# A change to a kernel

A Trainium2 kernel in raw Bass. Each change is traced through the code before it is run; then its result is given, and at the end why.

## The inputs

From the reference program:

~~~python
D_MODEL = 2048
BATCH = 1
SEQ = 256
DEPTH = 2
MEM_LEN = 256
HEAD_DIM = 128
MIX_W = D_MODEL
MEM_HEADS = 4
MEM_W = MEM_HEADS * HEAD_DIM
POOL_W = MIX_W - MEM_W
POOL_WINDOWS = (2, 4, 8, 16)
POOL_GROUPS = len(POOL_WINDOWS)
POOL_GC = POOL_W // POOL_GROUPS
NSA_W = MIX_W - MEM_W
NSA_HEADS = NSA_W // HEAD_DIM
NSA_KV_HEADS = 4
NSA_GROUP = NSA_HEADS // NSA_KV_HEADS
NSA_KV_W = NSA_KV_HEADS * HEAD_DIM
CMP_LEN = 32
CMP_STRIDE = 16
CMP_HID = 256
SEL_LEN = 64
SEL_TOPK = 16
WINDOW = 512
Q_CHUNK = 32
ROT_DIM = HEAD_DIM // 4
ROPE_THETA = 500000.0
NORM_EPS = 1e-6
FORCE_SCORE = 1e4
NEG_INF = -1e30
DEPTH_2 = 1
CHUNK = 64
Q_BLOCK = 128
HEAD_DIM_2 = 64
N_HEADS_DIFF = D_MODEL // (4 * HEAD_DIM_2)
N_HEADS_SB = D_MODEL // (4 * HEAD_DIM_2)
N_HEADS_CH = D_MODEL // (4 * HEAD_DIM_2)
DIFF_WIDTH = N_HEADS_DIFF * 2 * HEAD_DIM_2
SB_WIDTH = N_HEADS_SB * HEAD_DIM_2
CH_WIDTH = N_HEADS_CH * HEAD_DIM_2
MIX_WIDTH = DIFF_WIDTH + SB_WIDTH + CH_WIDTH
LEFT_CHUNKS = 8
def setup_inputs(seed=0):
    out = dict(first_inputs(seed))
    for name, value in second_inputs(seed + 1).items():
        if name != "x":
            out[name + "_2"] = value
    return out
def setup_inputs(seed=0):
    import zlib
    import numpy as np
    out = dict(_drawn_inputs(seed))
    spreads = {}
    factors = {'mem_norm_g': 8.0,
     'kv_norm_g': 5.76,
     'lambda_q2_2': 8.0,
     'lambda_k2_2': 7.136,
     'diff_subln_2': 2.77,
     'sb_norm_2': 2.828,
     'ch_norm_2': 2.772,
     'conv_b_2': 7.008,
     'cmp_pe': 5.885,
     'lambda_q1_2': 64.0,
     'lambda_k1_2': 8.0,
     'ffn_norm_2': 3.381}
    for name, (base, spread) in spreads.items():
        noise = np.random.default_rng([zlib.crc32(name.encode()), seed]).standard_normal(out[name].shape)
        drawn = base * np.exp(spread * noise) if base else spread * noise
        out[name] = jnp.asarray(drawn.astype(out[name].dtype))
    for name, factor in factors.items():
        out[name] = (out[name] * factor).astype(out[name].dtype)
    return out
~~~

## The kernel

This version passes the check below. Parts that the changes do not touch are left out, as marked.

~~~python
from contextlib import ExitStack
import math
import numpy as np
import concourse.bass as bass
from concourse import mybir
F32 = mybir.dt.float32
F32R = mybir.dt.float32r
I32 = mybir.dt.int32
BF16 = mybir.dt.bfloat16
ALU = mybir.AluOpType
ACT = mybir.ActivationFunctionType
AX = mybir.AxisListType
D = 2048
# ... lines 14 to 17 left out
NR = 3
UWP = UW + 64
SHIFT = 8
# ... lines 21 to 51 left out
        which = 1 if n in ("blk", "tri", "sbn") else 2 if n == "dd" else 0
# ... lines 53 to 79 left out
EPV = (1e-6, 1e-5, 1e-12)
# ... lines 81 to 99 left out
    for _ in range(2):
# ... lines 101 to 114 left out
    def wait_ge(self, name, value):
        if self.met.get(name, 0) < value:
            self.e.wait_ge(self.sems[name], value)
            self.met[name] = value
# ... lines 119 to 133 left out
    for _ in range(n):
        yield
    yield from steps
class Plan:
    def __init__(self, A):
        self.A = A
        self.units, self.end, self.bank, self.out, self.half, self.zb = [], {}, {}, {}, {}, []
# ... lines 141 to 143 left out
    def unit(self, ap, n, shift=0):
        self.units.append((ap, n, shift))
# ... lines 146 to 149 left out
        self.end[tile] = len(self.units)
# ... lines 151 to 192 left out
    def down(self, hv):
# ... lines 194 to 215 left out
def plan(A):
    P = Plan(A)
# ... lines 218 to 242 left out
    P.between = P.compress()
# ... lines 244 to 251 left out
    for _ in P.between:
# ... lines 253 to 277 left out
    for hv in range(2):
# ... lines 279 to 285 left out
        P.down(hv)
    return P
class Memory:
    def __init__(self, nc, ctx):
        def alloc(stack, name, shape, dt=F32):
            return stack.enter_context(nc.sbuf_tensor("s_" + name, shape, dt))
# ... lines 292 to 294 left out
        slots = fix("w", [128, NR, 2 * UWP], F32R)
        self.W = slots[:, :, :].rearrange("p r (s c) -> p r s c", s=2)
        self.GW = slots[:, :, 0:KT * 72].rearrange("p r (k c) -> p r k c", k=KT)
        self.WH, self.WL = self.W[:, :, 0, :], self.W[:, :, 1, :]
        self.X = fix("x", [128, KT, T])
# ... lines 300 to 311 left out
        self.EPS = fix("eps", [128, 4])
# ... lines 313 to 322 left out
        self.PSS = ctx.enter_context(nc.psum_tensor("pss", [128, 2, 512], F32))
# ... lines 324 to 343 left out
        self.TM = alloc(l00, "tm", [128, 2, D])
# ... lines 345 to 358 left out
        self.VCMP = alloc(l1, "vcmp", [128, 4, 128])
# ... lines 360 to 370 left out
        self.PCS = alloc(l1p, "pcs", [128, 2, 3, 4, 32])
# ... lines 372 to 397 left out
        ff = ExitStack()
        self.HID = alloc(ff, "hid", [128, 2, 22, T], F32R)
        self.GG = [alloc(ff, f"gg{i}", [128, T]) for i in range(2)]
        self.CV = [alloc(ff, f"cv{i}", [128, T]) for i in range(2)]
        self.UU = [alloc(ff, f"uu{i}", [128, T]) for i in range(2)]
        self.HH = [alloc(ff, f"hh{i}", [128, T]) for i in range(2)]
# ... lines 404 to 410 stand in the diff
        ff.close()
        all_.close()
    def con(self, n, w, rows=128):
        return self.C[0:rows, CON[n]:CON[n] + w]
    def con2(self, n, w):
# ... lines 416 to 422 left out
    def weights(self, c, part, n, shift):
        if n == KT * 36:
            return self.gate_weights(c % NR)[:, :, 36 * part:36 * part + 36]
        return self.W[:, c % NR, part, shift:shift + n]
    def staged(self, c, n):
        s = self.ST[:, c % NS, 0:n]
        return s.rearrange("p (k c) -> p k c", k=KT) if n == KT * 36 else s
    def hid(self, part):
        return self.HT[:, part, :, :].rearrange("p a (h n) -> p a h n", h=4)[:, :, :, 0:16]
    def product(self, bank):
# ... lines 433 to 438 stand in the diff
    return slice(512 * n, 512 * n + 512)
def both(R):
    return lambda k: (R[:, 0, k, :], R[:, :, k, :], R[:, 1, k, :])
def tensor_program(e, S, P, M):
# ... lines 443 to 445 left out
    def vacant(*banks):
        for b in banks:
            if b in held:
                w.wait_ge(*held[b])
    def unit():
        done[0] += 1
        side.tick()
    def three(o, wh, wl, x, first, last):
        xh, xl = x
        e.matmul(o, wh, xh, start=first, stop=False)
        e.matmul(o, wh, xl, start=False, stop=False)
        return e.matmul(o, wl, xh, start=False, stop=last)
    def ready(name, base=0):
        return lambda k: w.wait_ge(name + "l", base + k + 1)
    def b_unit(o, nk, k0, first, last, x, ready, mw=128):
        c = done[0]
        r = c % NR
        if c:
            w.wait_ge("wl", c + 1)
        for kk in range(nk):
            ws = slice(kk * mw, kk * mw + mw)
            ready(k0 + kk)
            xh, xx, _ = x(k0 + kk)
            begin, end = first and kk == 0, last and kk == nk - 1
            e.matmul(o, M.WH[:, r, ws], xx, start=begin, stop=False)
            m = e.matmul(o[:, T:2 * T], M.WL[:, r, ws], xh, start=False, stop=end)
        m.then_inc(S["units"], 1)
    def tile(t, x, ready, sizes=(8, 8), k0=0, mw=128):
        bank = P.bank[t]
        vacant(bank)
        held[bank] = P.out[t]
        k = k0
        for n, nk in enumerate(sizes):
            b_unit(M.product(bank)[0:mw, :], nk, k, n == 0, n == len(sizes) - 1, x, ready, mw)
            k += nk
            if n == len(sizes) - 1:
                assert done[0] + 1 == P.end[t], t
            unit()
    def group(tiles, x, ready, hook=None):
        for u in range(8):
            c = done[0]
            r = c % NR
# ... lines 488 to 493 left out
            else:
                steps = [(kk, p, 4 * kk + p) for p in (2, 3, 0, 1) for kk in range(2)]
            for k, p, n in steps:
                ws = slice(128 * n, 128 * n + 128)
                if k == 0:
                    vacant(P.bank[tiles[p]])
# ... lines 500 to 503 left out
                xh, xx, _ = x(k)
                if c == 0:
                    w.wait_ge("wh" if n >= 4 else "wh_a", 1)
                e.matmul(o[:, :], M.WH[:, r, ws], xx, start=k == 0, stop=False)
                if c == 0:
                    w.wait_ge("wl" if n >= 4 else "wl_a", 1)
                m = e.matmul(o[:, T:2 * T], M.WL[:, r, ws], xh, start=False, stop=k == 15)
# ... lines 511 to 513 left out
            unit()
    def pair(t, x, ready):
        banks = [P.bank[t, i] for i in range(2)]
        vacant(banks[0])
        for u in range(8):
            c = done[0]
            r = c % NR
            w.wait_ge("wl", c + 1)
            steps = [(kk, i) for i in range(2) for kk in range(2)] if u in (0, 7) else [(kk, i) for kk in range(2) for i in range(2)]
            for n, (kk, i) in enumerate(steps):
                if u == 0 and n == 2:
                    vacant(banks[1])
                k = 2 * u + kk
                ready(k)
                xh, _, xl = x(k)
                ts, ws = slice(128 * i, 128 * i + 128), slice(SHIFT + 512 * kk, SHIFT + 512 * kk + 512)
                o = M.product(banks[i])
                e.matmul(o[:, :], xh[:, ts], M.WH[:, r, ws], start=(k == 0), stop=False)
                e.matmul(o[:, :], xh[:, ts], M.WL[:, r, ws], start=False, stop=False)
                m = e.matmul(o[:, :], xl[:, ts], M.WH[:, r, ws], start=False, stop=(k == 15))
# ... lines 534 to 536 left out
            unit()
# ... lines 538 to 546 left out
    def down(hv):
        x, there = both(M.HID), ready("hid", 22 * hv)
        def products(n, u, r, steps):
            for kk, t in steps:
                k = 2 * u + kk
                there(k)
                xh, _, xl = x(k)
                ts, ws = slice(128 * t, 128 * t + 128), slice(SHIFT + 512 * kk, SHIFT + 512 * kk + 512)
                o = down_bank(M, n, t)
                e.matmul(o, xh[:, ts], M.WH[:, r, ws], start=(k == 0), stop=False)
                e.matmul(o, xh[:, ts], M.WL[:, r, ws], start=False, stop=False)
                m = e.matmul(o, xl[:, ts], M.WH[:, r, ws], start=False, stop=(k == 21))
# ... lines 559 to 564 stand in the diff
                held["st"[n % 2], t] = ("added", 2 * (4 * hv + n) + t + 1)
            apart = 8 if hv and n == 3 else 11
            for u in range(apart):
                w.wait_ge("wl", done[0] + 1)
                products(n, u, done[0] % NR, [(kk, t) for kk in range(2) for t in range(2)]).then_inc(S["units"], 1)
                unit()
            c = done[0]
# ... lines 572 to 580 stand in the diff
                for _ in range(4):
                    yield
                vacant(("t", t))
                w.wait_ge(*P.out["wo2", 4 * q + 3])
                for j in range(4):
                    m = e.transpose(M.PST[:, t, 128 * j:128 * j + 128], M.X[:, 4 * q + j, 128 * t:128 * t + 128], ident)
                m.then_inc(S["flip"], 1)
                held["t", t] = ("flat", 2 * q + t + 1)
    def norm_rows(n, parts):
        i = NORM[n]
        vacant(("o", i % 2))
# ... lines 592 to 595 left out
    def norm_cols(n, parts):
        i = NORM[n]
        vacant(("o", i % 2))
# ... lines 599 to 603 left out
    def transposes(n, srcs, pieces):
        vacant(("t", 0), ("t", 1))
# ... lines 606 to 610 left out
    def token_rows(n, ticks):
        for _ in range(ticks):
            yield
        i = NORM[n]
        vacant(("o", i % 2))
# ... lines 616 to 621 left out
    def lam():
        for _ in range(14):
            yield
        vacant(("o", 0))
# ... lines 626 to 628 left out
    def mem_head(l, j):
# ... lines 630 to 632 left out
        vacant(("s", j % 2))
# ... lines 634 to 637 left out
        for t in range(2):
            m = e.matmul(M.PSS[:, j % 2, t * T:t * T + T], q[:, j, t * 128:t * 128 + 128], mk[:, j, :], start=True, stop=True)
        m.then_inc(S["at_s"], 1)
        held["s", j % 2] = ("at_ex", n + 1)
        for _ in range(4):
# ... lines 643 to 649 left out
        vacant(("o", j % 2))
# ... lines 651 to 654 left out
    def pool_group(g):
        for i in range(3):
            tile(("z", 3 * g + i), H0, ready("h0"))
        for a, nt in ((0, 2), (2, 1)):
            c = done[0]
            r = c % NR
            w.wait_ge("wl", c + 1)
            w.wait_ge("rpl", g + 1)
            for i in range(a, a + nt):
                bank = ("t", 0) if i == 2 else ("o", i)
                o = M.PST[:, 0, 0:T] if i == 2 else M.PSO[i][:, 0:T]
                vacant(bank)
                for k in range(3):
                    ws = slice(((i - a) * 3 + k) * 128, ((i - a) * 3 + k + 1) * 128)
                    m = three(o, M.WH[:, r, ws], M.WL[:, r, ws], (M.RP[g % 2][:, 0, k, :], M.RP[g % 2][:, 1, k, :]), k == 0, k == 2)
# ... lines 670 to 675 left out
            unit()
# ... lines 677 to 679 left out
    def compress():
        for v in range(2):
            for _ in range(3 if v == 0 else 0):
                yield
            vacant(("t", 0))
            for m in range(8):
                c = done[0]
                r = c % NR
# ... lines 688 to 690 left out
                for i in range(4):
                    ws = slice(i * 256, i * 256 + 256)
                    x = e.matmul(M.PST[:, 0, :], zb[:, i, :], M.W[:, r, :, ws], start=(m == 0 and i == 0), stop=(m == 7 and i == 3))
# ... lines 694 to 700 left out
            vacant(("s", 0))
# ... lines 702 to 713 left out
            for k in range(2):
                ws = slice(k * 128, k * 128 + 128)
# ... lines 716 to 748 left out
        for _ in range(8):
# ... lines 750 to 772 left out
    def nsa_head(h):
# ... lines 774 to 785 left out
        for _ in range(4):
# ... lines 787 to 803 left out
        e.matmul(ob[:, 0:T], M.VCMP[:, g, :], M.PCT[:, rr, :], start=False, stop=True).then_inc(S["at_o"], 1)
# ... lines 805 to 827 left out
        for _ in range(5 if p == 3 else 4):
# ... lines 829 to 865 left out
        for _ in range(7):
# ... lines 867 to 907 left out
        for _ in range(5):
# ... lines 909 to 1013 left out
    for hv in range(2):
# ... lines 1015 to 1024 left out
def scalar_program(e, S, P, M):
    w, side, done = Waits(e, S), Side(), [0]
    def split():
# ... lines 1028 to 1031 left out
        _, n, shift = P.units[c]
        w.wait_ge(f"st{c % NS}", 16 * (c // NS + 1))
        if c >= NR:
            w.wait_ge("units", c - NR + 1)
        e.activation(M.weights(c, 0, n, shift), M.staged(c, n), ACT.Copy).then_inc(S["wh"], 1)
    def nxt(n=1):
        for _ in range(n):
# ... lines 1039 to 1042 left out
    def high(R, j, src, gain, name):
        e.activation(R[:, 0, j, :], src, ACT.Copy, scale=gain).then_inc(S[name + "h"], 1)
    def rsqrt(n, dst, src, eps):
        i = NORM[n]
        w.wait_ge("nr_mm", i + 1)
        e.activation(dst, src, ACT.Ln, scale=1.0 / D, bias=M.EPS[:, eps:eps + 1]).then_inc(S["nr_act"], 1)
        w.wait_ge("nr_act", 2 * i + 1)
        e.activation(dst, dst, ACT.Exp, scale=-0.5).then_inc(S["nr_act"], 1)
# ... lines 1051 to 1054 left out
    def v_tile(t, dst, rc):
        w.wait_ge("units", P.end[t, 1])
        e.activation(dst, M.product(P.bank[t, 1])[:, :], ACT.Copy, scale=M.RC[rc][:, 1:2]).then_inc(S["out_act"], 1)
# ... lines 1058 to 1074 left out
    def first(half):
        done[0], ws = 1, slice(512 * half, 512 * half + 512)
        w.wait_ge(("st_a", "st0")[half], 16)
        e.activation(M.WH[:, 0, ws], M.ST[:, 0, ws], ACT.Copy).then_inc(S[("wh_a", "wh")[half]], 1)
# ... lines 1079 to 1085 left out
    def token_norm(n, rc, ticks):
        i = NORM[n]
        for _ in range(ticks):
# ... lines 1089 to 1101 left out
        e.activation(M.RC[rc][:, :], M.CSM[:, i, :], ACT.Ln, scale=1.0 / D, bias=M.EPS[:, 0:1]).then_inc(S["nr_act"], 1)
        w.wait_ge("nr_act", 2 * i + 1)
        e.activation(M.RC[rc][:, :], M.RC[rc][:, :], ACT.Exp, scale=-0.5).then_inc(S["nr_act"], 1)
        for _ in range(4):
# ... lines 1106 to 1108 left out
    def x_high():
        w.wait_ge("units", P.end[("mv", 0), 1])
# ... lines 1111 to 1114 left out
    def setup():
        for _ in range(6):
# ... lines 1117 to 1119 left out
        for _ in range(6):
# ... lines 1121 to 1127 left out
        e.activation(M.LV[:, 0:2], M.PSO[0][:, 0:2], ACT.Exp).then_inc(S["lam_act"], 1)
    def mem_head(l, j):
# ... lines 1130 to 1137 left out
        for i in range(2):
            x = e.activation(src[:, i * T:i * T + T], M.PSS[:, j % 2, i * T:i * T + T], ACT.Exp,
                             bias=sv[:, 4 + i:5 + i], accum_out=sv[:, 8 + i:9 + i])
        x.then_inc(S["at_ex"], 1)
        for _ in range(3):
# ... lines 1143 to 1150 left out
    def rp_split(g):
        w.wait_ge("win", g + 1)
        if g >= 2:
            w.wait_ge("units", P.end["wp", 3 * g - 4])
# ... lines 1155 to 1176 left out
    def compress():
        def zb(v, m):
            Z = (M.KC, M.VC)[v]
            w.wait_ge("zz", 3)
# ... lines 1181 to 1194 left out
        for v in range(2):
# ... lines 1196 to 1206 left out
            e.activation(M.ET[v][:, 0:128], M.PSS[:, 0, 0:128], ACT.Tanh, scale=0.5).then_inc(S["hct_a"], 1)
# ... lines 1208 to 1212 left out
            w.wait_ge("zz", 4)
            if v:
                w.wait_ge("units", P.end["cw2", 0])
# ... lines 1216 to 1222 left out
    def gates():
        yield
        w.wait_ge("gt_mm", 1)
        e.activation(M.GT[:, :, :].rearrange("p t c -> p (t c)"), M.PSO[1][:, 0:72], ACT.Exp, scale=-1.0).then_inc(S["gt_act"], 1)
# ... lines 1227 to 1249 left out
        for _ in range(3):
# ... lines 1251 to 1254 left out
        for _ in range(3):
# ... lines 1256 to 1263 left out
    def square(n):
# ... lines 1265 to 1269 left out
        e.activation(M.ZT[n % 2][:, :], M.PSO[n % 2][:, 0:T], ACT.Square).then_inc(S["hn_sq"], 1)
# ... lines 1271 to 1274 left out
    def head_rsqrt(n, dim, eps):
# ... lines 1276 to 1279 left out
        e.activation(r, M.PSO[n % 2][:, T:2 * T], ACT.Ln, scale=1.0 / dim, bias=M.EPS[:, eps:eps + 1]).then_inc(S["hn_act"], 1)
        w.wait_ge("hn_act", 2 * n + 1)
        e.activation(r, r, ACT.Exp, scale=-0.5).then_inc(S["hn_act"], 1)
    def ch_pair(p):
# ... lines 1284 to 1286 left out
        for t, (a, b) in enumerate(CSEG):
            for i in range(2):
                k = 2 * t + i
                x = e.activation(sc[:, i, a:b], sc[:, i, a:b], ACT.Exp, bias=sv[:, 4 + k:5 + k], accum_out=sv[:, 8 + k:9 + k])
        x.then_inc(S["l2_ex"], 1)
        for _ in range(4 if p == 3 else 3):
# ... lines 1293 to 1305 left out
    def sb_pair(p):
# ... lines 1307 to 1316 left out
        e.activation(sc[:, :, :], sc[:, :, :], ACT.Exp, scale=-1.0).then_inc(S["sb_act"], 1)
        yield
        w.wait_ge("sb_act", 4 * p + 2)
        e.activation(sc[:, :, :], sc[:, :, :], ACT.Ln, bias=1.0).then_inc(S["sb_act"], 1)
# ... lines 1321 to 1329 left out
        e.activation(s2[:, :, :], s2[:, :, :], ACT.Exp).then_inc(S["sb_exp"], 1)
# ... lines 1331 to 1338 left out
    def diff_head(h):
# ... lines 1340 to 1345 left out
        for t, (a, b) in enumerate(CSEG):
            for i in range(2):
                k = 2 * t + i
                x = e.activation(sc[:, i, a:b], M.PSS[:, i, a:b], ACT.Exp, bias=sv[:, 4 + k:5 + k], accum_out=sv[:, 8 + k:9 + k])
        x.then_inc(S["l2_ex"], 1)
        for _ in range(4):
# ... lines 1352 to 1365 left out
    def hidden(j):
        i, hv = j % 22, j // 22
# ... lines 1368 to 1371 left out
        e.activation(M.CV[j % 2][:, :], M.GG[j % 2][:, :], ACT.Identity, scale=M.vec("cw2", j), bias=M.vec("cb", j)).then_inc(S["ff_c"], 1)
# ... lines 1373 to 1379 left out
        w.wait_ge("units", P.end["wo2", KT - 1] if hv == 0 else P.end["wd", 0, 3])
        e.activation(M.HID[:, 0, i, :], M.HH[j % 2][:, :], ACT.Copy).then_inc(S["hidh"], 1)
    def flips():
        for q in range(4):
            for t in range(2):
                for _ in range(4):
                    yield
                w.wait_ge("flip", 2 * q + t + 1)
                e.activation(M.OT[:, t, block(q)], M.PST[:, t, :], ACT.Copy).then_inc(S["flat"], 1)
    def square_out(n, t):
        w.wait_ge("added", 2 * (4 + n) + t + 1)
# ... lines 1391 to 1396 stand in the diff
            square_out(n, t)
    def scale_out(n, t):
        w.wait_ge("xg", 2 * n + t + 1)
        src = M.OT[:, t, block(n)]
        e.activation(src, src, ACT.Copy, scale=M.FR[:, t:t + 1]).then_inc(S["f_act"], 1)
# ... lines 1402 to 1410 left out
    for half, name in enumerate(("st_a", "st0")):
        ws = slice(512 * half, 512 * half + 512)
        e.dma_start(M.ST[:, 0, ws], P.units[0][0][:, ws]).then_inc(S[name], 16)
# ... lines 1414 to 1451 left out
    def post_kv(j):
        w.wait_ge(*P.out["wo0", j])
        w.wait_ge("units", P.end["z", 11])
        high(M.RH, j, M.X[:, j, :], M.vec("kvg", j), "kv")
# ... lines 1456 to 1460 left out
    w.wait_ge("units", P.end["wo0", KT - 1])
# ... lines 1462 to 1487 left out
    def post_c(j):
        w.wait_ge(*P.out["wo1", j])
        w.wait_ge("gfa", 1)
        w.wait_ge("units", P.end["zm", 1, 3])
        high(M.RY, j, M.X[:, j, :], M.GFA[:, j:j + 1], "hc")
# ... lines 1493 to 1497 left out
        e.activation(M.PSQ[j % 2][:, :], M.X[:, j, :], ACT.Square).then_inc(S["sqp"], 1)
        e.activation(M.ZT[j % 2][:, :], M.X[:, j, :], ACT.Square, scale=M.vec("fing", j)).then_inc(S["sqg"], 1)
# ... lines 1500 to 1518 left out
    def post_f(j):
        w.wait_ge(*P.out["wo2", j])
        w.wait_ge("units", P.end["ka", 7])
        high(M.RY, j, M.X[:, j, :], M.vec("ffng", j), "hf")
    residual("wo2", post_f, early=12)
    for hv in range(2):
# ... lines 1525 to 1537 left out
            nxt(3)
        for n in range(4):
            nxt(11)
            if hv and n == 0:
                tables()
# ... lines 1543 to 1558 stand in the diff
    if k < 12:
        return ("l2_o", 5 + (k - 4) // 2) if k % 2 else ("sb_lo", (k - 4) // 2 + 1)
    return "l2_tr", k - 12 + 5
def vector_program(e, S, P, M):
    w, side, done, chained = Waits(e, S), Side(), [0], [0]
# ... lines 1564 to 1568 left out
        _, n, shift = P.units[c]
# ... lines 1570 to 1572 left out
        for _ in range(n):
# ... lines 1574 to 1583 left out
    def refine(n, r, src, tmp, add):
        i = NORM[n]
        w.wait_ge("nr_act", 2 * i + 2)
        e.scalar_tensor_tensor(tmp, src, add, r, ALU.add, ALU.mult).then_inc(S["nr_dve"], 1)
        w.wait_ge("nr_dve", 3 * i + 1)
        e.scalar_tensor_tensor(tmp, tmp, -0.5 / D, r, ALU.mult, ALU.mult).then_inc(S["nr_dve"], 1)
        w.wait_ge("nr_dve", 3 * i + 2)
        e.scalar_tensor_tensor(r, tmp, 1.5, r, ALU.add, ALU.mult).then_inc(S["nr_dve"], 1)
    def norm_rows(n, rb, eps):
        refine(n, M.RB[rb][:, :], M.PSO[NORM[n] % 2][:, 0:T], M.NW[:, :], EPV[eps] * D)
    def norm_cols(n, rc, eps):
        refine(n, M.RC[rc][:, :], M.PSO[NORM[n] % 2][:, 0:2], M.CW[:, 0:2], EPV[eps] * D)
    def normed(n):
        w.wait_ge("nr_dve", 3 * NORM[n] + 3)
    def whole(t):
        w.wait_ge("units", P.end[t])
        return M.product(P.bank[t])
    def summed(t, dst, rows=128):
        return e.tensor_reduce(dst, whole(t)[0:rows, :].rearrange("p (s t) -> p t s", s=2), AX.X, ALU.add)
    def scaled(t, dst, scale, rb, rows=128):
        chain(summed(t, dst, rows))
        link()
        if scale is None:
            e.tensor_tensor(dst, dst, M.RB[rb][0:rows, :], ALU.mult).then_inc(S["out"], 1)
        else:
            e.scalar_tensor_tensor(dst, dst, scale, M.RB[rb][0:rows, :], ALU.mult, ALU.mult).then_inc(S["out"], 1)
    def tiles(name, n, dst, scale, rb):
        for j in range(n):
            nxt()
            scaled((name, j), dst[:, j, :], scale, rb)
# ... lines 1614 to 1624 left out
    def silu(*t):
# ... lines 1626 to 1633 left out
        e.scalar_tensor_tensor(dst[:, :], M.ET[i % 2][:, :], 1.0, M.ZT[i % 2][:, :], ALU.add, ALU.mult).then_inc(S["z_d"], 1)
# ... lines 1635 to 1648 left out
    def first(half):
        done[0], ws = 1, slice(512 * half, 512 * half + 512)
        w.wait_ge(("wh_a", "wh")[half], 1)
        e.tensor_tensor(M.WL[:, 0, ws], M.ST[:, 0, ws], M.WH[:, 0, ws], ALU.subtract).then_inc(S[("wl_a", "wl")[half]], 1)
    def token_norm(n, rc, ticks):
        i = NORM[n]
        for _ in range(ticks):
            yield
        w.wait_ge("sqt", 2 * i + 2)
        e.tensor_reduce(M.CSM[:, i, :], M.CSQ[:, i, :, :], AX.X, ALU.add).then_inc(S["csm"], 1)
        yield
        yield
        refine(n, M.RC[rc][:, :], M.CSM[:, i, :], M.CW[:, 0:2], EPV[0] * D)
# ... lines 1662 to 1670 left out
        for _ in range(5):
# ... lines 1672 to 1724 left out
    def maxima(n, src, name):
        sv = M.STAT[:, n % 8, :]
        e.tensor_reduce(sv[:, 4:6], src[:, :, 0:128], AX.X, ALU.max, negate=True)
        e.tensor_reduce(sv[:, 6:8], src[:, :, 128:384], AX.X, ALU.max, negate=True).then_inc(S[name], 1)
    def mem_head(l, j):
# ... lines 1730 to 1734 left out
        e.tensor_reduce(sv[:, 4:6], M.PSS[:, j % 2, :].rearrange("p (t w) -> p t w", t=2), AX.X, ALU.max, negate=True).then_inc(S["at_mx"], 1)
# ... lines 1736 to 1739 left out
        for _ in range(3):
# ... lines 1741 to 1757 left out
    def pool_group(g):
# ... lines 1759 to 1762 left out
        w.wait_ge("units", P.end["wp", 3 * g + 1])
# ... lines 1764 to 1766 left out
        w.wait_ge("units", P.end["wp", 3 * g + 2])
        pool_y(g, 2)
        nxt()
    def add(t, j):
        b = whole(t)
        chain(e.tensor_tensor(M.X[:, j, :], b[:, T:2 * T], M.X[:, j, :], ALU.add))
        link()
        e.tensor_tensor(M.X[:, j, :], b[:, 0:T], M.X[:, j, :], ALU.add).then_inc(S["out"], 1)
    def residual(name, post, order=(0, 1), early=4, units=2, begin=None):
        for n, m in enumerate(order):
            for j in range(early):
# ... lines 1778 to 1782 left out
                add((name, j) if last else (name, "part", m, j), j)
# ... lines 1784 to 1786 left out
        for j in range(early, KT):
# ... lines 1788 to 1790 left out
            add((name, j), j)
# ... lines 1792 to 1796 left out
    def h1_low(a, b):
        for j in range(a, b):
            low(M.RY, j, M.X[:, j, :], M.vec("ng1", j), "h1")
            yield
    def rope(r, x2, cos, sin, n, wd, rr, made, by="rp"):
# ... lines 1802 to 1807 left out
        e.tensor_tensor(rr, rr, sin.unsqueeze(1).broadcast_to([32, n, wd]), ALU.mult).then_inc(S[by + "_m"], 1)
        e.tensor_tensor(x2, x2, cos.unsqueeze(1).broadcast_to([32, n, wd]), ALU.mult).then_inc(S[by + "_m"], 1)
        yield
        w.wait_ge(by + "_m", 2 * r + 2)
        e.tensor_tensor(x2, x2, rr, ALU.add).then_inc(S[by + "_c"], 1)
# ... lines 1813 to 1823 left out
    def compress():
        def zb(v, m):
            w.wait_ge("zbh", 8 * v + m + 1)
            Z = (M.KC, M.VC)[v]
            for i in range(4):
                l = 4 * m + i
                x = e.scalar_tensor_tensor(M.zb(m, 1, i), Z[:, :, l:l + 16 * 14 + 1:16], M.vec("pe", 32 * v + l),
                                           M.zb(m, 0, i).bitcast(F32), ALU.add, ALU.subtract)
# ... lines 1832 to 1838 left out
        for v in range(2):
# ... lines 1840 to 1846 left out
            w.wait_ge("units", P.end["cw1", v])
            w.wait_ge("z_d", 16)
            e.tensor_reduce(M.ZT[v][:, :], M.PST[:, 0, :].rearrange("p (s t) -> p t s", s=2), AX.X, ALU.add).then_inc(S["hsum"], 1)
# ... lines 1850 to 1856 left out
            chain(e.tensor_scalar(he, he, 1.0, 0.5, ALU.add, ALU.mult))
            link()
            e.tensor_tensor(hs, M.PSS[:, 0, 0:128], he, ALU.mult).then_inc(S["hcs"], 1)
# ... lines 1860 to 1862 left out
            e.tensor_tensor(M.hid(1), hs.rearrange("p (a h n) -> p a h n", a=2, h=4), M.hid(0).bitcast(F32), ALU.subtract).then_inc(S["htl"], 1)
            yield
            if v == 0:
                zb(1, 1)
            w.wait_ge("units", P.end["cw2", v])
            if v == 0:
                e.tensor_copy(M.KCMP[:, :, :].rearrange("p h n -> p (h n)"), M.PSO[0][:, 0:128]).then_inc(S["cmp"], 1)
            else:
                w.wait_ge("vz", 1)
                for g in range(4):
                    ps = slice(32 * g, 32 * g + 15)
                    x = e.tensor_copy(M.VCMP[ps, g, :], M.PSO[0][ps, 0:128])
                x.then_inc(S["cmp"], 1)
            split()
            if v == 0:
                side.start(later(1, rope(0, M.KCMP[0:32, :, 0:15], M.COS[:, 31:256:16], M.SIN[:, 31:256:16], 4, 15, rtc, ("cmp", 1))))
            yield
    def gates():
# ... lines 1881 to 1884 left out
        chain(e.tensor_scalar(gf, gf, 1.0, None, ALU.add))
        link()
        e.reciprocal(gf, gf).then_inc(S["gts"], 1)
    def cmp_softmax():
        w.wait_ge("cs_mm", 1)
        sc = M.SC1[0][:, :, :].rearrange("p a b -> p (a b)")
        sv = M.PSS[:, 0, 0:384].rearrange("p (t h n) -> p t h n", t=2, h=12)
        cv = sc[:, 0:384].rearrange("p (t h n) -> p t h n", t=2, h=12)
        st = sc[:, 384:408].rearrange("p (t h) -> p t h", t=2)
        for t in range(2):
            ca = M.con("ca", 32)[:, t * 16:t * 16 + 15].unsqueeze(1).broadcast_to([128, 12, 15])
            x = e.tensor_tensor(cv[:, t, :, 0:15], sv[:, t, :, 0:15], ca, ALU.add)
        x.then_inc(S["cs_add"], 1)
        w.wait_ge("cs_add", 1)
        chain(e.tensor_reduce(st, cv[:, :, :, 0:15], AX.X, ALU.max))
# ... lines 1900 to 1904 left out
        chain(e.tensor_reduce(st, cv[:, :, :, 0:15], AX.X, ALU.add))
        link()
        chain(e.reciprocal(sc[:, 384:408], sc[:, 384:408]))
        link()
        w.wait_ge("gts", 1)
        chain(e.tensor_tensor(st, st, M.GT[:, :, 0:36:3], ALU.mult))
        for t in range(2):
            c01 = M.con("c01", 32)[:, t * 16:t * 16 + 15].unsqueeze(1).broadcast_to([128, 12, 15])
            chain(e.tensor_tensor(cv[:, t, :, 0:15], cv[:, t, :, 0:15], c01, ALU.mult))
        link()
        w.wait_ge("pz", 1)
        for t in range(2):
            for r in range(3):
                x = e.tensor_tensor(M.PCS[:, t, r, :, 0:15], cv[:, t, r:12:3, 0:15], st[:, t, r:12:3].unsqueeze(2).broadcast_to([128, 4, 15]), ALU.mult)
        x.then_inc(S["pcs"], 1)
    def nsa_head(h):
        n = HEAD["nsa"] + h
        sv = M.STAT[:, n % 8, :]
        w.wait_ge("at_s", n + 1)
        if n >= 8:
            w.wait_ge("at_nm", n - 7)
        maxima(n, M.PSS, "at_mx")
# ... lines 1927 to 1933 left out
        for _ in range(4):
# ... lines 1935 to 1938 left out
    def eff_norms():
# ... lines 1940 to 1946 left out
        for j in range(KT):
            w.wait_ge("hcl", j + 1)
            e.scalar_tensor_tensor(M.X[:, j, :], M.X[:, j, :], M.vec("fing", j), M.RB[0][:, :], ALU.mult, ALU.mult).then_inc(S["x2"], 1)
# ... lines 1950 to 1957 left out
    def ch_pair(p):
# ... lines 1959 to 1964 left out
        e.tensor_tensor(sc[:, :, 0:128], M.PSS[:, :, 0:128], bt[:, :, 128:256], ALU.add)
        e.tensor_tensor(sc[:, :, 128:384], M.PSS[:, :, 128:384], bt, ALU.add).then_inc(S["ch_bias"], 1)
# ... lines 1967 to 1973 left out
        for _ in range(7 if p == 3 else 6):
            yield
        finish_head(p, M.vec("chn", p), 1.0)
    def sb_pair(p):
# ... lines 1978 to 1980 left out
        z = M.PSS[:, :, 0:384]
# ... lines 1982 to 1985 left out
        e.tensor_tensor(s2[:, :, :], z, neg, ALU.add).then_inc(S["sb_neg"], 1)
        for _ in range(4):
# ... lines 1988 to 1990 left out
        e.scalar_tensor_tensor(sc[:, :, :], s2[:, :, :], 0.0, sc[:, :, :], ALU.max, ALU.add).then_inc(S["sb_max"], 1)
# ... lines 1992 to 1996 left out
        for _ in range(5):
            yield
        finish_head(n, M.vec("sbn", p), 1.0)
    def diff_head(h):
# ... lines 2001 to 2005 left out
        maxima(n, M.PSS, "l2_mx")
# ... lines 2007 to 2017 left out
        for t, (p, q) in enumerate(CSEG):
            x = e.scalar_tensor_tensor(sc[:, 0, p:q], sc[:, 0, p:q], sv[:, 12 + 2 * t:13 + 2 * t], sc[:, 1, p:q], ALU.mult, ALU.add)
        x.then_inc(S["df_w"], 1)
        for _ in range(4 if h == 7 else 6):
            yield
        finish_head(8 + h, M.vec("subln", 0), 1.0 - LAM0)
    def hidden(j):
# ... lines 2025 to 2028 left out
        e.scalar_tensor_tensor(cv[:, 1:T], gg[:, 0:T - 1], M.vec("cw1", j), cv[:, 1:T], ALU.mult, ALU.add).then_inc(S["ff_v"], 1)
        w.wait_ge("ff_v", 2 * j + 1)
        e.scalar_tensor_tensor(cv[:, 2:T], gg[:, 0:T - 2], M.vec("cw0", j), cv[:, 2:T], ALU.mult, ALU.add).then_inc(S["ff_v"], 1)
# ... lines 2032 to 2082 left out
    def post_kv(j):
        low(M.RH, j, M.X[:, j, :], M.vec("kvg", j), "kv")
# ... lines 2085 to 2132 left out
    def post_c(j):
        w.wait_ge("gfa", 1)
        low(M.RY, j, M.X[:, j, :], M.GFA[:, j:j + 1], "hc")
# ... lines 2136 to 2158 left out
    for h in range(8):
        if h >= 3:
            w.wait_ge("l2_s", 9 + h - 3)
        for c, (n, scale) in enumerate((("qa", 0.125), ("ka", None))):
            nxt()
            scaled((n, h), M.QA[h % 3][:, c, :], scale, 1)
            nxt()
        side.start(diff_head(h))
    def post_f(j):
        low(M.RY, j, M.X[:, j, :], M.vec("ffng", j), "hf")
# ... lines 2169 to 2171 left out
    def add_down(hv, n, t):
        w.wait_ge(*down_done(P, hv, n, t))
        if hv:
            w.wait_ge("added", 2 * n + t + 1)
        else:
# ... lines 2177 to 2200 stand in the diff
        scaled(("wg", j), M.GG[j % 2][:, :], None, 0)
        side.start(hidden(j))
    def wu(j):
        if j >= 2:
            w.wait_ge("ff_h", j - 1)
        scaled(("wu", j), M.UU[j % 2][:, :], None, 0)
    for hv in range(2):
# ... lines 2208 to 2221 left out
            nxt(2)
            wu(j)
            nxt()
        for n in range(4):
# ... lines 2226 to 2235 stand in the diff
    def ticks(n):
        for _ in range(n):
            side.tick()
    def chain(ins):
# ... lines 2240 to 2244 left out
    def square(acc, j, src, name):
# ... lines 2246 to 2253 left out
        e.tensor_tensor(acc, acc, b, ALU.add).then_inc(S[name], 1)
    def normalize(pieces, name):
        for ap, scale in pieces:
            x = e.tensor_scalar(ap, ap, scale, None, ALU.mult)
# ... lines 2258 to 2269 left out
        for _ in range(4):
            yield
        put_y(YAT[f"mem{l}"] + j, (M.RY, M.RH)[l], 12 + j)
    def windows(g):
# ... lines 2274 to 2278 left out
        while sh < win:
# ... lines 2280 to 2282 left out
            chain(e.tensor_tensor(dst[:, :, sh:T], src[:, :, sh:T], src[:, :, 0:T - sh], ALU.add))
# ... lines 2284 to 2306 left out
        for _ in range(5):
# ... lines 2308 to 2310 left out
        for _ in range(5):
# ... lines 2312 to 2341 left out
        for _ in range(4 if p == 3 else 3):
            yield
        square_parts(p)
        for _ in range(4):
# ... lines 2346 to 2349 left out
        for _ in range(6):
# ... lines 2351 to 2353 left out
        for _ in range(3):
            yield
        square_parts(4 + p)
        for _ in range(4):
# ... lines 2358 to 2366 left out
        for _ in range(4):
            yield
        square_parts(8 + h)
        for _ in range(1 if h == 7 else 4):
# ... lines 2371 to 2374 left out
        for _ in range(5):
# ... lines 2376 to 2389 left out
    for i in range(3):
        e.memset(M.EPS[:, i:i + 1], EPV[i]).then_inc(S["eps"], 1)
    e.memset(M.OEPS[:, :], EPV[0]).then_inc(S["eps"], 1)
# ... lines 2393 to 2412 left out
    def post_kv(j):
        w.wait_ge(*P.out["wo0", j])
        square(M.ACC[0][:, :], j, M.X[:, j, :], "sqk")
    residual(post_kv)
    ticks(8)
    w.wait_ge("units", P.end["wo0", KT - 1])
    for i in range(3):
        e.memset(M.ZB[i][:, :, :].bitcast(F32), 0.0).then_inc(S["zz"], 1)
    e.memset(M.HT[:, :, :, :].bitcast(F32), 0.0).then_inc(S["zz"], 1)
    e.memset(M.VCMP[:, :, :], 0.0).then_inc(S["vz"], 1)
    ticks(8)
    ticks(32)
    side.drain()
    ticks(24)
    tick()
    ticks(4)
    w.wait_ge("cmp", 2)
    e.memset(M.PCS[:, :, :, :, :], 0.0).then_inc(S["pz"], 1)
    ticks(4)
    for h in range(12):
        ticks(2)
        side.start(nsa_head(h))
    for j in range(4):
        ticks(2)
        side.start(mem_head(1, j))
    def post_c(j):
        for acc, src, made, name in ((M.ACC[0], M.PSQ, "sqp", "sqc1"), (M.ACC[1], M.ZT, "sqg", "sqc2")):
# ... lines 2440 to 2442 left out
            else:
                w.wait_ge(name, j)
                e.tensor_tensor(acc[:, :], acc[:, :], src[j % 2][:, :], ALU.add).then_inc(S[name], 1)
# ... lines 2446 to 2459 left out
    def post_f(j):
        w.wait_ge(*P.out["wo2", j])
        square(M.ACC[0][:, :], j, M.X[:, j, :], "sqf")
    residual(post_f, early=12)
    for hv in range(2):
# ... lines 2465 to 2475 left out
        for n in range(4):
            ticks(11)
            if hv and n < 3:
                for t in range(2):
                    w.wait_ge("sqx", 2 * n + t + 1)
# ... lines 2481 to 2486 stand in the diff
    def weights():
        c = issued[0]
        if c >= NTOT:
            return
        issued[0] += 1
        ap, n, _ = P.units[c]
# ... lines 2493 to 2499 left out
        for _ in range(n):
# ... lines 2501 to 2518 left out
    for g in range(4):
        e.dma_start(M.X[:, 4 * g:4 * g + 4, :], A["x"][:, 4 * g:4 * g + 4, :]).then_inc(S[f"l_x{g}"], 16)
# ... lines 2521 to 2523 left out
    while issued[0] < P.end["wo1", KT - 1] + 9:
# ... lines 2525 to 2528 left out
    e.dma_start(M.SC2[2][:, :, :].rearrange("p a b -> p (a b)")[:, 0:NCON3], A["con3"]).then_inc(S["l_con3"], 16)
    while issued[0] < P.end["wo2", KT - 1] + 12:
        weights()
    w.wait_ge("units", P.end["wo2", KT - 1])
# ... lines 2533 to 2543 stand in the diff
        assert len(P.units) == NTOT, len(P.units)
        S = Sems(nc, ctx)
        M = Memory(nc, ctx)
        block = ctx.enter_context(nc.Block())
        @block.tensor
        def _(e):
            tensor_program(e, S, P, M)
        @block.scalar
        def _(e):
            scalar_program(e, S, P, M)
        @block.vector
        def _(e):
            vector_program(e, S, P, M)
        @block.gpsimd
        def _(e):
            pool_program(e, S, P, M)
        @block.sync
# ... lines 2561 to 2576 left out
def layout(i):
# ... lines 2578 to 2580 left out
    for n in ("x", "mem"):
        A[n + "t"] = np.ascontiguousarray(i[n][0].reshape(2, 128, D).transpose(1, 0, 2))
# ... lines 2583 to 2624 left out
    A["wd"] = np.concatenate([v_pack(w[h * 2816:(h + 1) * 2816]) for h in range(2)])
    A["fg"] = np.ascontiguousarray(np.broadcast_to(i["final_norm_2"], (128, D)))
    return A
def kernel(**inputs):
# ... lines 2629 to 2633 left out
    out = nc.dram_tensor("out", (2, 128, D), F32, kind="ExternalOutput").ap()
    program(nc, A, out)
    r = run_bass_kernel_spmd(nc, [{"in_" + n: a for n, a in arrays.items()}], core_ids=[0])
    return np.ascontiguousarray(r.results[0]["out"]).reshape(1, T, D)
~~~

## The check

Each version is built for the chip and then run in the instruction-level simulator with its race detector on. The run must end, and the outputs must be finite and agree with the reference within bounds. A version can fail by a data race, a semaphore race, a deadlock, NaN or inf, wrong values, a read of memory that it has not written, or a refusal by the build. The simulator fills memory that was never written with NaN and refuses most reads of bytes that still belong to an earlier tile.

## Change 1, to the kernel above

~~~diff
--- before.py
+++ after.py
@@ -404,7 +404,8 @@
         self.OT = alloc(ff, "ot", [128, 2, D])
         self.FG = alloc(ff, "fg", [128, D])
         self.JK = [alloc(ff, f"jk{i}", [128, 512]) for i in range(2)]
-        self.SS = alloc(ff, "ss", [128, 2, 4])
+        self.SS = alloc(ff, "ss", [128, 2, 5])
+        self.FB = alloc(ff, "fb", [128, 2])
         self.FS = alloc(ff, "fs", [128, 2])
         self.FR = alloc(ff, "fr", [128, 2])
         self.FW = alloc(ff, "fw", [128, 2])
@@ -433,6 +434,8 @@
         return self.PSG[bank[1]] if bank[0] == "g" else self.PST[:, bank[1], :]
 def down_bank(M, n, t):
     return (M.PSS, M.PST)[n % 2][:, t, :]
+def last_bank(M):
+    return M.PSS[:, 0, 0:256]
 def down_done(P, hv, n, t):
     return ("units", P.end["wd", hv, n]) if t else ("down", 4 * hv + n + 1)
 def block(n):
@@ -559,6 +562,25 @@
                 if k == 21 and t == 0:
                     m.then_inc(S["down"], 1)
             return m
+        def last_columns(c):
+            for h in range(2):
+                if h:
+                    vacant(("s", 0))
+                o = last_bank(M) if h else down_bank(M, 3, 1)[:, 0:256]
+                for u in range(8, 11):
+                    r = (c + u - 8) % NR
+                    for kk in range(2):
+                        k = 2 * u + kk
+                        xh, _, xl = x(k)
+                        ws = slice(SHIFT + 512 * kk + 256 * h, SHIFT + 512 * kk + 256 * h + 256)
+                        e.matmul(o, xh[:, 128:256], M.WH[:, r, ws], start=h == 1 and k == 16, stop=False)
+                        e.matmul(o, xh[:, 128:256], M.WL[:, r, ws], start=False, stop=False)
+                        m = e.matmul(o, xl[:, 128:256], M.WH[:, r, ws], start=False, stop=k == 21)
+                    if h:
+                        m.then_inc(S["units"], 1)
+                        unit()
+                if not h:
+                    m.then_inc(S["down"], 1)
         for n in range(4):
             for t in range(2):
                 vacant(("st"[n % 2], t))
@@ -572,9 +594,8 @@
             for u in range(apart, 11):
                 w.wait_ge("wl", c + u - apart + 1)
                 products(n, u, (c + u - apart) % NR, [(0, 0), (1, 0)])
-            for u in range(apart, 11):
-                products(n, u, (c + u - apart) % NR, [(0, 1), (1, 1)]).then_inc(S["units"], 1)
-                unit()
+            if apart < 11:
+                last_columns(c)
     def flips():
         for q in range(4):
             for t in range(2):
@@ -1391,6 +1412,18 @@
         if n:
             w.wait_ge("sqx", 2 * n + t - 1)
         e.activation(M.JK[t][:, :], M.OT[:, t, block(n)], ACT.Square, accum_out=M.SS[:, t, n:n + 1]).then_inc(S["sqx"], 1)
+    def square_last(h):
+        c = slice(1536 + 256 * h, 1792 + 256 * h)
+        w.wait_ge("added", 16 + h)
+        w.wait_ge("sqx", 6)
+        e.activation(M.JK[1][:, 256 * h:256 * h + 256], M.OT[:, 1, c], ACT.Square, accum_out=M.SS[:, 1, 3 + h:4 + h]).then_inc(S["sqx"], 1)
+    def root(t):
+        r = M.FR[:, t:t + 1]
+        w.wait_ge("f_dve", 6 * t + 3)
+        w.wait_ge("sqx", 7 + 2 * t)
+        e.activation(r, M.SS[:, t, 3 + t:4 + t], ACT.Ln, scale=1.0 / D, bias=M.FB[:, t:t + 1]).then_inc(S["f_act"], 1)
+        w.wait_ge("f_act", 4 * t + 1)
+        e.activation(r, r, ACT.Exp, scale=-0.5).then_inc(S["f_act"], 1)
     def squares(n):
         for t in range(2):
             yield
@@ -1543,16 +1576,17 @@
             if hv and n < 3:
                 side.start(squares(n))
     side.drain()
-    for t in range(2):
-        square_out(3, t)
-        w.wait_ge("f_dve", 6 * t + 1)
-        r = M.FR[:, t:t + 1]
-        e.activation(r, M.FS[:, t:t + 1], ACT.Ln, scale=1.0 / D, bias=M.EPS[:, 0:1]).then_inc(S["f_act"], 1)
-        w.wait_ge("f_act", 4 * t + 1)
-        e.activation(r, r, ACT.Exp, scale=-0.5).then_inc(S["f_act"], 1)
-        w.wait_ge("f_dve", 6 * t + 4)
-        for n in range(2):
-            scale_out(n, t)
+    square_out(3, 0)
+    root(0)
+    square_last(0)
+    w.wait_ge("f_dve", 6)
+    scale_out(2, 0)
+    scale_out(1, 0)
+    square_last(1)
+    root(1)
+    w.wait_ge("f_dve", 13)
+    scale_out(2, 1)
+    scale_out(1, 1)
 def sc2_left(k):
     if k < 4:
         return "l2_tr", k + 1
@@ -2177,24 +2211,51 @@
             w.wait_ge("flat", 2 * n + t + 1)
         x = M.OT[:, t, block(n)]
         e.tensor_tensor(x, down_bank(M, n, t), x, ALU.add).then_inc(S["added"], 1)
-    def finish(t):
-        w.wait_ge("sqx", 6 + t + 1)
-        e.tensor_reduce(M.FS[:, t:t + 1], M.SS[:, t, :], AX.X, ALU.add).then_inc(S["f_dve"], 1)
+    def add_last(h):
+        if h:
+            w.wait_ge("units", P.end["wd", 1, 3])
+            w.wait_ge("added", 16)
+            x, o = M.OT[:, 1, 1792:2048], last_bank(M)
+        else:
+            w.wait_ge("down", 9)
+            w.wait_ge("added", 8)
+            x, o = M.OT[:, 1, 1536:2048], down_bank(M, 3, 1)
+        e.tensor_tensor(x, o, x, ALU.add).then_inc(S["added"], 1)
+    def before_last(t):
+        s = M.FS[:, t:t + 1]
+        w.wait_ge("sqx", 5 + 3 * t)
+        e.tensor_reduce(s, M.SS[:, t, 0:3 + t], AX.X, ALU.add).then_inc(S["f_dve"], 1)
+        w.wait_ge("f_dve", 6 * t + 1)
+        e.tensor_scalar(s, s, EPV[0] * D, None, ALU.add).then_inc(S["f_dve"], 1)
+        w.wait_ge("f_dve", 6 * t + 2)
+        e.tensor_scalar(M.FB[:, t:t + 1], s, 1.0 / D, None, ALU.mult).then_inc(S["f_dve"], 1)
+    def refine_last(t):
         s, r, v = M.FS[:, t:t + 1], M.FR[:, t:t + 1], M.FW[:, t:t + 1]
         w.wait_ge("f_act", 4 * t + 2)
-        w.wait_ge("f_dve", 6 * t + 1)
-        e.scalar_tensor_tensor(v, s, EPV[0] * D, r, ALU.add, ALU.mult).then_inc(S["f_dve"], 1)
-        w.wait_ge("f_dve", 6 * t + 2)
+        e.scalar_tensor_tensor(v, M.SS[:, t, 3 + t:4 + t], s, r, ALU.add, ALU.mult).then_inc(S["f_dve"], 1)
+        w.wait_ge("f_dve", 7 * t + 4)
         e.scalar_tensor_tensor(v, v, -0.5 / D, r, ALU.mult, ALU.mult).then_inc(S["f_dve"], 1)
-        w.wait_ge("f_dve", 6 * t + 3)
+        w.wait_ge("f_dve", 7 * t + 5)
         e.scalar_tensor_tensor(r, v, 1.5, r, ALU.add, ALU.mult).then_inc(S["f_dve"], 1)
-        w.wait_ge("f_dve", 6 * t + 4)
+        w.wait_ge("f_dve", 7 * t + 6)
         w.wait_ge("l_con3", 32)
-        x = M.OT[:, t, block(3)]
-        e.scalar_tensor_tensor(x, x, r, M.FG[:, block(3)], ALU.mult, ALU.mult).then_inc(S["f_dve"], 1)
-        w.wait_ge("xg", 4 + t + 1)
-        x = M.OT[:, t, block(2)]
-        e.tensor_scalar(x, x, r, None, ALU.mult).then_inc(S["f_dve"], 1)
+    def scale_last(t, a, b):
+        x = M.OT[:, t, a:b]
+        return e.scalar_tensor_tensor(x, x, M.FR[:, t:t + 1], M.FG[:, a:b], ALU.mult, ALU.mult).then_inc(S["f_dve"], 1)
+    def finish():
+        add_last(0)
+        refine_last(0)
+        before_last(1)
+        add_last(1)
+        w.wait_ge("f_dve", 10)
+        scale_last(0, 1536, 2048)
+        refine_last(1)
+        scale_last(1, 1792, 2048)
+        w.wait_ge("xg", 7)
+        x = M.OT[:, 1, 1536:1792]
+        e.tensor_scalar(x, x, M.FR[:, 1:2], None, ALU.mult).then_inc(S["f_dve"], 1)
+        x = M.OT[:, 1, 0:512]
+        e.tensor_scalar(x, x, M.FR[:, 1:2], None, ALU.mult).then_inc(S["f_dve"], 1)
     def wg(j):
         if j >= 2:
             w.wait_ge("ff_v", 2 * j - 2)
@@ -2226,10 +2287,13 @@
             nxt(11)
             if hv and n == 3:
                 side.drain()
-            for t in range(2):
-                add_down(hv, n, t)
-                if hv and n == 3:
-                    finish(t)
+            if hv and n == 3:
+                before_last(0)
+                add_down(hv, n, 0)
+                finish()
+            else:
+                for t in range(2):
+                    add_down(hv, n, t)
 def pool_program(e, S, P, M):
     w, side, chained = Waits(e, S), Side(), [0]
     tick = side.tick
@@ -2481,6 +2545,12 @@
                     w.wait_ge("l_con3", 32)
                     x = M.OT[:, t, block(n)]
                     e.tensor_tensor(x, x, M.FG[:, block(n)], ALU.mult).then_inc(S["xg"], 1)
+    w.wait_ge("f_dve", 6)
+    x = M.OT[:, 0, block(0)]
+    e.tensor_scalar(x, x, M.FR[:, 0:1], None, ALU.mult).then_inc(S["f_pool"], 1)
+    w.wait_ge("sqx", 8)
+    x = M.OT[:, 1, 1536:1792]
+    e.tensor_tensor(x, x, M.FG[:, 1536:1792], ALU.mult).then_inc(S["xg"], 1)
     side.drain()
 def sync_program(e, S, P, M, A, out):
     w, issued = Waits(e, S), [1]
@@ -2533,11 +2603,21 @@
     e.dma_start(M.FG[:, :], A["fg"]).then_inc(S["l_con3"], 16)
     while issued[0] < NTOT:
         weights()
-    for t in range(2):
-        for n, name, i in ((3, "f_dve", 6 * t + 5), (0, "f_act", 4 * t + 3), (2, "f_dve", 6 * t + 6), (1, "f_act", 4 * t + 4)):
-            w.wait_ge(name, i)
-            e.dma_start(out[t, :, block(n)], M.OT[:, t, block(n)]).then_inc(S["stored"], 16)
-    w.wait_ge("stored", 128)
+    def store(t, a, b):
+        e.dma_start(out[t, :, a:b], M.OT[:, t, a:b]).then_inc(S["stored"], 16)
+    w.wait_ge("f_act", 3)
+    w.wait_ge("f_dve", 10)
+    store(0, 1024, 2048)
+    w.wait_ge("f_act", 4)
+    w.wait_ge("f_pool", 1)
+    store(0, 0, 1024)
+    w.wait_ge("f_act", 7)
+    w.wait_ge("f_dve", 15)
+    store(1, 1024, 2048)
+    w.wait_ge("f_act", 8)
+    w.wait_ge("f_dve", 16)
+    store(1, 0, 1024)
+    w.wait_ge("stored", 64)
 def program(nc, A, out):
     with ExitStack() as ctx:
         P = plan(A)
~~~

### Trace

**Step 1. The diff in order.**
- Memory: `SS` grows from `[128,2,4]` to `[128,2,5]`, and `FB` `[128,2]` is new. Growth is 16 bytes per partition before padding.
- `last_bank`: `PSS[:, 0, 0:256]`.
- Tensor: `last_columns(c)` replaces the final t=1 loop. It touches `PST[:,1,0:256]`, `PSS[:,0,0:256]`, weight slots, `down` and `units`.
- Scalar: `square_last`, `root` and a new tail order touch `JK[1]`, `SS`, `FB`, `FR`, `sqx` and `f_act`.
- Vector: `finish(t)` becomes `add_last`, `before_last`, `refine_last`, `scale_last` and `finish()`. They touch `OT`, `FS`, `FB`, `FW`, `FR`, `added` and `f_dve`.
- Vector main loop: n=3 of hv=1 takes the new path.
- Pool: one multiply by `FR` on `OT[:,0,0:512]` (`f_pool`) and one by `FG` on `OT[:,1,1536:1792]` (`xg`).
- Sync: four stores replace eight, and the final wait is 64.

**Step 2. Tensor slots and units.** For hv=1, n=3, `apart` is 8. Units 0 to 7 run as before, and the t=0 parts of u=8,9,10 run after waits for `wl` up to c+3. `last_columns` reads the same slots `(c+u-8) % 3`. Do the slots stay valid through the h=0 pass? `units` rises only in the h=1 pass, after that slot's last matmul, so no slot is released early. Three `unit()` calls match the three removed. For n<3 or hv=0, `apart` is 11 and both the old loop and the new call are empty. This closes.

**Step 3. The sum in PSUM.** Columns 256:512 of the t=1 output receive k=0..15 in `PST[:,1,256:512]`. The h=1 pass puts k=16..21 into `PSS[:,0,0:256]`, with `start` true only at k=16, first matmul. `add_last(0)` adds all 512 PST columns, and `add_last(1)` adds the 256 PSS columns into `OT[:,1,1792:2048]`. The two partial sums together cover all 22 tiles. For h=0, columns 0:256 continue with start=False through k=21. The arithmetic is right.

Columns 256:512 of PST never see `stop=True`. The Trainium skill's PSUM page says the last flag has no observable effect and that a synchronised read of a partial sum is allowed. That is a hardware statement; how the simulator views the open half is not shown.

**Step 4. Bank ownership.** Is `PSS[:,0,:]` free when h=1 starts? Its last user is n=2, t=0, with `held["s",0] = ("added", 2*(4+2)+0+1) = 13`, and `vacant(("s", 0))` waits for that. While it is written, the vector reads PST banks. One `[128,512]` F32 plane is 2048 bytes, exactly a bank, so the two do not collide. `w.wait_ge("units", P.end["wd", 1, 3])` orders the PSS read after the last matmul.

**Step 5. `down` and `added`.** `down` gets one increment for each of eight (hv, n) blocks at t=0, so the h=0 increment is the ninth and `w.wait_ge("down", 9)` matches it. `added` reaches 8 after hv=0, 14 after n=2 of hv=1, 15 at n=3 t=0, 16 at `add_last(0)` and 17 at `add_last(1)`. `square_last(h)` waits for 16+h. These agree.

**Step 6. `sqx`.** `squares` gives 6 increments. Then `square_out(3,0)` gives 7, `square_last(0)` 8 and `square_last(1)` 9. `before_last(0)` needs `SS[:,0,0:3]`, whose last element is increment 5, and it waits for 5. `before_last(1)` reads `SS[:,1,0:4]` and waits for 8. `root(0)` waits for 7 and `root(1)` for 9. Every element is written before it is read.

**Step 7. `f_dve` on the vector queue.** Each increment in program order:
- `before_last(0)`: reduce 1, add 2, multiply 3. Its internal waits are for 1 and 2.
- `add_down(1,3,0)` and `add_last(0)` increment only `added`.
- `refine_last(0)`: waits for `f_act` 2, then gives 4, 5 and 6. Its waits `7 * t + 4`, `+5` and `+6` are for 4, 5 and 6.
- `before_last(1)`: 7, 8, 9. Its waits are for 7 and 8.
- `add_last(1)`: `added` only.
- Next comes `w.wait_ge("f_dve", 10)`, with the count at 9.
- `scale_last(0, 1536, 2048)` after it would give 10.
- `refine_last(1)` would give 11, 12, 13, then `scale_last(1)` 14 and the two `tensor_scalar` lines 15 and 16.

Who supplies the tenth increment before the wait? Among printed lines, all `f_dve` increments are on the vector engine, and the tenth is `scale_last(0, ...)`, behind the wait on the same queue.

**Step 8. Could the count be one higher?** `refine_last(1)` waits for 7+4=11 after its first product, which fits ten increments before it, `scale_last(0)` included. The scalar waits for 9 before `root(1)`, which fits `before_last(1)` ending at 9. Sync waits for 10, 15 and 16, which fit the list. The old version had `finish(0)` wait for 1 right after its first increment and end at 6, so a hidden earlier increment would have made those waits pass too soon. Could `Waits` drop the wait? `met` holds 8 at that point, and 8 < 10, so the wait is emitted.

**Step 9. The other engines at that point.** The scalar gets `f_dve` 9, runs `square_last(1)` once `added` is 17, finishes `root(1)`, then stops at `w.wait_ge("f_dve", 13)`. Pool needs `f_dve` 6 and `sqx` 8, so it finishes. Sync stops at `w.wait_ge("f_dve", 10)` after `f_act` 3. The vector never moves. Nobody left can raise `f_dve`.

**Step 10. Remaining data accesses.** `scale_out(2,0)` and `scale_out(1,0)` follow `xg` 5 and 3 and `f_dve` 6. `square_last` writes separate halves of `JK[1]` after `sqx` 6. Pool's multiply of `OT[:,1,1536:1792]` follows `sqx` 8, which is that slice's square. Pool's operands are all in SBUF, so they are legal. `FB` is written by increment 3 or 9 before `root` reads it. The stores cover all columns, and 4 times 16 is 64. The creation of `f_pool` is among the lines left out.

**Step 11. Weighing.** No earlier race, wrong operand or unwritten read is found on the way to the wait. The open accumulation half of PST is the only other doubt, and the hardware rule permits it. The wait for `f_dve` 10 ahead of its own tenth increment holds on every schedule. The forecast is a hang with vector, scalar and sync all stopped.

Verdict before the run: it deadlocks (chance of passing: 3 in 100).

### Result

The version failed with a data race.

~~~text
RaceCondition: Single-core race (core 0)
READ(s_ot) without proper synchronization with prior op WRITE(s_ot) which is Pool instruction #375, but this READ is only synchronized with Pool instructions through #374.
Prior Instruction I-20584 :  PL TensorTensor wait:S[q_l_con3]>=32 out=[dt.float32@s_ot_set:[[4096, 128], [1, 512]]] in=[dt.float32@s_ot_set:[[4096, 128], [1, 512]], dt.float32@s_fg_set:[[2048, 128], [1, 512]]] op=AluOpType.mult  update:S[q_xg]++1
Current Instruction I-20596 :  PL TensorScalarPtr wait:S[q_f_dve]>=6 out=[dt.float32@s_ot_set:[[4096, 128], [1, 512]]] in=[dt.float32@s_ot_set:[[4096, 128], [1, 512]], dt.float32@s_fr_set:[[2, 128], [1, 1]]] op0=AluOpType.mult reverse0=False op1=AluOpType.bypass reverse1=False apply_transpose=False is_tensor_scalar_addr=False is_scalar_tensor_tensor=False is_tensor_tensor_scan=False negate_second_output=False  update:S[q_f_pool]++1
~~~

## Trying a fix

The message sets Pool's `TensorScalarPtr` I-20596, which waits for `f_dve` 6 and increments `f_pool`, against Pool's own multiply I-20584, #375, which increments `xg`. The read is synchronized only through #374. The new code scales `OT[:, 0, block(0)]`; the multiply by `FG` for n=0, t=0 wrote those 512 columns and gave `xg` 1. Queue order does not guarantee its data, and change 1's `w.wait_ge("f_dve", 6)` orders only `FR`. The repair supplies `xg` 1 before the read, at the reader. The other late scalings already wait for their multiplies. Step 7's fault also stands in the vector's `finish()`: only `scale_last(0, ...)` can supply count 10. Its inputs are ordered by `f_act` 2, `f_dve` 6 and `l_con3` 32, so that wait goes.

~~~diff
--- before.py
+++ after.py
@@ -2248,5 +2248,4 @@
         before_last(1)
         add_last(1)
-        w.wait_ge("f_dve", 10)
         scale_last(0, 1536, 2048)
         refine_last(1)
@@ -2547,4 +2546,5 @@
                     e.tensor_tensor(x, x, M.FG[:, block(n)], ALU.mult).then_inc(S["xg"], 1)
     w.wait_ge("f_dve", 6)
+    w.wait_ge("xg", 1)
     x = M.OT[:, 0, block(0)]
     e.tensor_scalar(x, x, M.FR[:, 0:1], None, ALU.mult).then_inc(S["f_pool"], 1)
~~~

`xg` 1 is given before Pool reaches its new wait, so the read is ordered and no cycle arises. With the vector's wait gone, `scale_last(0, ...)` supplies 10, `refine_last(1)` 11 to 13, and the last three operations 14 to 16, as scalar and sync expect. No count moves. The remaining risk is the PST half read without `stop=True`, or a race behind the first one; the traced accesses show none. Chance of passing: 85 in 100.

The patched version passed the check.

The run confirms that the two hunks together pass, the read of PST's columns 256:512 included; neither was tested alone, and the patched version was not run on a chip. The patch cures both faults and gives up no part of the change. The try's "Queue order does not guarantee its data" is too broad for a chip: here each Q7 core rereads only its own share.

## Why change 1 failed

The rule that decides the reported fault is the check's: program order on Pool does not order a read after a write. In the passing kernel the scalar engine scaled this block, and `scale_out` asked for `w.wait_ge("xg", 2 * n + t + 1)`. No printed wait ahead of `f_dve` 6 on the vector or scalar queue asks for `xg`, so nothing carried that order to Pool.

The Trainium skill's GPSIMD page limits the measured hazard to partitions that a different core wrote. Both operands here start at partition 0 and span 128, so each core rereads its own share and starts the next instruction only after finishing that share. By that account only the checker objects to this pair; the added wait makes the order explicit.

The second fault has its own rule: a wait cannot be met by an increment that stands behind it on the same queue.

The trace in hindsight. Step 9 went wrong: "Pool needs `f_dve` 6 and `sqx` 8, so it finishes". Step 10 checked Pool's multiply by `FG` but never asked who last wrote the bytes of the `f_pool` multiply, and Step 11 then claimed that no earlier race stood in the way. The diff shows the dropped wait: `scale_out` is no longer called with n=0, and its Pool replacement waits only for `f_dve`.

The hang of Steps 7 to 9 survives a recount, and the patched version deletes the wait behind it. The reported run stopped at the race, so the hang itself was not run. Pool's read needs only `f_dve` 6, which is reached before the vector engine stalls, so the race should have been ranked first.

To carry over. When an operation moves to the engine that produced its input, list the waits of the removed call and check that the consumer is still ordered after the producer's increment, by its own wait or an explicit drain, or through a chain of waits. The check asks for this even on one Pool queue. Place every fault found on the same timeline before ranking a hang first.
